# A change to a kernel

A Trainium2 kernel in Tile for eight cores. Each change is traced through the code before it is run; then its result is given, and at the end why.

## The inputs

From the reference program:

~~~python
D_MODEL = 2048
BATCH = 1
SEQ = 1024
DEPTH = 1
N_META = 16
MIX_WIDTH = D_MODEL
CONV_HEADS = 8
CONV_CH = MIX_WIDTH // 2
CONV_K = 31
POOL_WINDOWS = (2, 4, 8, 16)
POOL_GROUPS = len(POOL_WINDOWS)
POOL_CH = MIX_WIDTH - CONV_CH
POOL_GROUP_CH = POOL_CH // POOL_GROUPS
IN_COLS = 2 * CONV_CH + POOL_CH
N_EXPERT_GROUPS = 4
EXPERTS_PER_GROUP = 8
N_EXPERTS = N_EXPERT_GROUPS * EXPERTS_PER_GROUP
TOP_K = 2
EXPERT_HIDDEN = D_MODEL // 4
EXPERT_BLOCK = 128
DEEPNORM_ALPHA = (2.0 * DEPTH) ** 0.25
DEEPNORM_BETA = (8.0 * DEPTH) ** -0.25
LN_EPS = 1e-5
kernel_name = "hymba_conformer_pool_hmoe_deepnorm"
_first_inputs = setup_float32
_narrow_inputs = setup_float32
~~~

The reference program's inputs, by name, type and shape, before any split over the cores:

~~~text
x: bfloat16 [1, 1024, 2048]
meta_tokens: bfloat16 [16, 2048]
ln_in_g: bfloat16 [2048]
ln_in_b: bfloat16 [2048]
w_in: bfloat16 [1, 2048, 3072]
b_in: bfloat16 [1, 3072]
conv_w: bfloat16 [1, 31, 1, 1024]
conv_b: bfloat16 [1, 1024]
conv_ln_g: bfloat16 [1, 1024]
conv_ln_b: bfloat16 [1, 1024]
pool_w: bfloat16 [1, 4, 256, 256]
pool_b: bfloat16 [1, 4, 256]
pool_scale: bfloat16 [1, 1024]
w_out: bfloat16 [1, 2048, 2048]
b_out: bfloat16 [1, 2048]
ln_mix_g: bfloat16 [1, 2048]
ln_mix_b: bfloat16 [1, 2048]
router_group_w: bfloat16 [1, 2048, 4]
router_group_b: bfloat16 [1, 4]
router_expert_w: bfloat16 [1, 2048, 32]
router_expert_b: bfloat16 [1, 32]
w_gate: bfloat16 [1, 32, 2048, 512]
w_up: bfloat16 [1, 32, 2048, 512]
w_down: bfloat16 [1, 32, 512, 2048]
ln_ffn_g: bfloat16 [1, 2048]
ln_ffn_b: bfloat16 [1, 2048]
~~~

## The kernel

This version passes the check below. Parts that the changes do not touch are left out, as marked.

~~~python
import concourse.bass as bass
import concourse.tile as tile
from concourse import mybir
BF = mybir.dt.bfloat16
F32 = mybir.dt.float32
I32 = mybir.dt.int32
U32 = mybir.dt.uint32
ACT = mybir.ActivationFunctionType
ALU = mybir.AluOpType
GROUPS = [list(range(8))]
ALPHA = 2.0 ** 0.25
# ... lines 12 to 18 stand in the diff
        "conv_w": (None, None, None, cg),
        "conv_b": (None, cg),
# ... lines 21 to 29 stand in the diff
    shape = list(v.shape)
    shape[axis] = n
    return v.to_broadcast(shape)
def kernel(tc, ins, outs):
    nc = tc.nc
    out = outs[0]
    pid = nc.partition_id()
    half = pid // 4
    cg = pid % 4
    dram = tc.tile_pool(name="dram", bufs=1, space=bass.MemoryType.DRAM)
    arena_p = tc.tile_pool(name="arena", bufs=1)
    keep_p = tc.tile_pool(name="keep", bufs=1)
    with dram as dr, arena_p as arena, keep_p as keep:
        K = 1024
# ... lines 44 to 50 stand in the diff
        nc.scalar.dma_start(out=hx[14:30, 0, :], in_=ins["meta_tokens"][:, :])
        nc.scalar.dma_start(out=hx[0:30, 1, :], in_=ins["x"][0, 482:512, :])
        for i in range(4):
            nc.sync.dma_start(out=xt[i][:], in_=ins["x"][0, bass.ds(half * 512 + i * 128, 128), :])
        w_in = at([128, 3, 16, 256], BF, "w_in", 48 * K)
        for j in (0, 1, 2):
            for q in range(2):
                nc.sync.dma_start(
                    out=w_in[:, j, q * 8:(q + 1) * 8, :],
                    in_=ins["w_in"][0, q * 1024:(q + 1) * 1024, bass.ds(cg * 256 + j * 1024, 256)].rearrange("(k p) c -> p k c", p=128),
                )
        wo = [at([128, 4, 2048], BF, f"wo{q}", (96 + 16 * q) * K) for q in range(4)]
        ident = keep.tile([128, 128], BF, name="ident")
        nc.gpsimd.memset(ident[:], 1.0)
        nc.gpsimd.affine_select(out=ident[:], in_=ident[:], pattern=[[1, 128]], compare_op=ALU.is_equal, fill=0.0, base=0, channel_multiplier=-1)
        identf = keep.tile([128, 128], F32, name="identf")
        nc.vector.tensor_copy(identf[:], ident[:])
        ones = keep.tile([128, 128], BF, name="ones")
        nc.vector.memset(ones[:], 1.0)
        upper = keep.tile([128, 128], BF, name="upper")
# ... lines 71 to 78 stand in the diff
        nc.gpsimd.iota(iP[:], pattern=[[0, 1]], base=0, channel_multiplier=1, allow_small_or_imprecise_dtypes=True)
        tab = keep.tile([128, 8], F32, name="tab")
        for g in range(4):
            nc.vector.memset(tab[:, g:g + 1], 1.0 / (2 << g))
            nc.vector.memset(tab[:, g + 4:g + 5], 1.0 / (2 << g))
        tab2 = keep.tile([128, 8], F32, name="tab2")
        nc.vector.memset(tab2[:, 0:4], 0.0)
        nc.vector.memset(tab2[:, 4:8], 1.0)
        invw = keep.tile([128, 1], F32, name="invw")
        nc.vector.tensor_copy(invw[:], tab[:, bass.ds(pid, 1)])
        mpad = keep.tile([128, 1], F32, name="mpad")
        nc.vector.tensor_copy(mpad[:], tab2[:, bass.ds(pid, 1)])
        mixg = at([128, 2048], BF, "mixg", 24 * K)
        mixb = at([128, 2048], BF, "mixb", 28 * K)
        h1 = keep.tile([128, 2048], BF, name="h1")
        def rstd_of(pool, var, n, tag):
            r = pool.tile([128, 1], F32, name="rstd" + tag)
            t = pool.tile([128, 1], F32, name="vare" + tag)
            nc.vector.tensor_scalar(out=t[:n], in0=var, scalar1=EPS, scalar2=None, op0=ALU.add)
            nc.gpsimd.tensor_tensor(out=r[:n], in0=t[:n], in1=mhalf[:n], op=ALU.pow)
            return r
        def ln_stats(pool, src, n, tag):
            st = pool.tile([128, 4, 6], F32, name="st" + tag)
            for c in range(4):
                nc.vector.bn_stats(out=st[:n, c, :], in_=src[:n, c * 512:(c + 1) * 512])
            mv = pool.tile([128, 2], F32, name="mv" + tag)
            nc.vector.bn_aggr(out=mv[:n], in_=st[:n])
            return mv, rstd_of(pool, mv[:n, 1:2], n, tag)
        with tc.tile_pool(name="pa", bufs=1) as pa:
# ... lines 108 to 116 left out
            addrows("lig", ins["ln_in_g"][:], 16)
            addrows("lib", ins["ln_in_b"][:], 16)
            for j, nm in enumerate(("ba", "bg", "bu")):
                nc.sync.dma_start(out=rows[r0:r0 + 2, :], in_=ins["b_in"][0, bass.ds(cg * 256 + j * 1024, 256)].rearrange("(n p) -> n p", p=128))
                vec[nm] = r0
                r0 += 2
            addrows("cb", ins["conv_b"][0, :], 2)
            addrows("pb", ins["pool_b"][0, 0, :], 2)
            addrows("ps", ins["pool_scale"][0, :], 2)
            addrows("clg", ins["conv_ln_g"][0, :], 8)
            addrows("clb", ins["conv_ln_b"][0, :], 8)
            cw = pa.tile([32, 256], BF, name="cw")
            nc.scalar.dma_start(out=cw[0:31, :], in_=ins["conv_w"][0, :, 0, :])
            pw = pa.tile([128, 2, 256], BF, name="pw")
            nc.scalar.dma_start(out=pw[:], in_=ins["pool_w"][0, 0].rearrange("(k p) e -> p k e", p=128))
            cols = keep.tile([128, 64], F32, name="cols")
            cwT = pa.tile([128, 2, 32], BF, name="cwT")
            psA = tc.tile_pool(name="psA", bufs=2, space=bass.MemoryType.PSUM)
            with psA as ps:
                tp0 = ps.tile([128, 64], BF, name="tp0", tag="tp")
                nc.tensor.transpose(tp0[:], rows[:], ident[:64, :64])
                nc.vector.tensor_copy(cols[:], tp0[:])
                for ct in range(2):
                    tp1 = ps.tile([128, 32], BF, name="tp1", tag="tp")
                    nc.tensor.transpose(tp1[:, :31], cw[:31, ct * 128:(ct + 1) * 128], ident[:31, :31])
# ... lines 142 to 145 left out
                nc.vector.tensor_mul(pbs[:], cols[:, vec["pb"]:vec["pb"] + 2], cols[:, vec["ps"]:vec["ps"] + 2])
                diag = at([128, 2, 31, 128], BF, "diag", 32 * K)
                for ct in range(2):
                    nc.gpsimd.tensor_tensor(
                        out=diag[:, ct], in0=bcast(ident[:], 1, 31),
                        in1=bcast(cwT[:, ct, :31], 2, 128), op=ALU.mult)
                hsel = at([32, 2048], BF, "hsel", 132 * K)
                nc.vector.tensor_copy(hsel[:30].unsqueeze(1), hx[:30, bass.ds(half, 1), :])
                srcs = [(hsel, 30)] + [(xt[i], 128) for i in range(4)]
                for i, (t, n) in enumerate(srcs):
                    mv, rs = ln_stats(pa, t, n, f"f{i}")
                    nc.vector.tensor_scalar(out=t[:n], in0=t[:n], scalar1=mv[:n, 0:1], scalar2=rs[:n], op0=ALU.subtract, op1=ALU.mult)
                hT = at([128, 16, NT], BF, "hT", 72 * K)
                for kt in range(16):
                    tp = ps.tile([128, NT], BF, name="tpx", tag="tp")
                    ks = slice(kt * 128, (kt + 1) * 128)
                    nc.tensor.transpose(tp[:, 0:30], hsel[:30, ks], ident[:30, :30])
                    for i in range(4):
                        nc.tensor.transpose(tp[:, 30 + i * 128:158 + i * 128], xt[i][:, ks], ident[:])
                    if kt % 2 == 0:
                        nc.scalar.activation(hT[:, kt, :], tp[:], ACT.Identity, bias=col("lib", kt), scale=col("lig", kt))
                    else:
                        nc.vector.tensor_scalar(out=hT[:, kt, :], in0=tp[:], scalar1=col("lig", kt), scalar2=col("lib", kt), op0=ALU.mult, op1=ALU.add)
                NH = NT // 2
                def proj(j, ct):
                    p = ps.tile([128, 2, 512], F32, name="pj", tag="big")
                    for s in range(2):
                        for kt in range(16):
                            nc.tensor.matmul(p[:, s, :NH], lhsT=w_in[:, j, kt, ct * 128:(ct + 1) * 128],
                                             rhs=hT[:, kt, s * NH:(s + 1) * NH], start=(kt == 0), stop=(kt == 15))
# ... lines 176 to 179 left out
                for ct in range(2):
                    pg = proj(1, ct)
                    sig = pa.tile([128, 2, NH], BF, name="sig")
                    nc.scalar.activation(sig[:], pg[:, :, :NH], ACT.Sigmoid, bias=col("bg", ct))
                    pv = proj(0, ct)
                    v = pa.tile([128, NT], BF, name=f"v{ct}")
                    nc.vector.scalar_tensor_tensor(out=v[:].rearrange("p (a b) -> p a b", a=2), in0=pv[:, :, :NH], scalar=col("ba", ct), in1=sig[:], op0=ALU.add, op1=ALU.mult)
                    nc.vector.tensor_scalar(out=v[:, 0:14], in0=v[:, 0:14], scalar1=mpad[:], scalar2=None, op0=ALU.mult)
                    vt.append(v)
# ... lines 189 to 191 left out
                for ct in range(2):
                    pu = proj(2, ct)
                    u = pa.tile([128, NT], F32, name="u")
                    nc.scalar.activation(u[:].rearrange("p (a b) -> p a b", a=2), pu[:, :, :NH], ACT.Identity, bias=col("bu", ct))
                    cs = pa.tile([128, NT + 1], F32, name="cs")
                    nc.vector.memset(cs[:, 0:1], 0.0)
                    nc.vector.tensor_tensor_scan(out=cs[:, 1:NT + 1], data0=onesf[:], data1=u[:], initial=0.0, op0=ALU.mult, op1=ALU.add)
                    win = pa.tile([128, 512], F32, name="win")
                    nc.vector.tensor_tensor(out=win[:], in0=cs[:, 31:543], in1=cs[:, bass.ds(31 - wwin, 512)], op=ALU.subtract)
                    nc.vector.scalar_tensor_tensor(out=d[:, ct, :], in0=win[:], scalar=invw[:], in1=u[:, 30:], op0=ALU.mult, op1=ALU.subtract)
                for ct in range(2):
                    pc = ps.tile([128, 512], F32, name="pc", tag="c")
                    for k in range(31):
                        nc.tensor.matmul(pc[:], lhsT=diag[:, ct, k, :], rhs=vt[ct][:, k:k + 512], start=(k == 0), stop=(k == 30))
                    nc.scalar.activation(send[:, :, ct, :], pc[:].rearrange("p (s t) -> p s t", s=8), ACT.Identity, bias=col("cb", ct))
                for et in range(2):
                    pp = ps.tile([128, 512], F32, name="pp", tag="c")
                    for ct in range(2):
                        nc.tensor.matmul(pp[:], lhsT=pw[:, ct, et * 128:(et + 1) * 128], rhs=d[:, ct, :], start=(ct == 0), stop=(ct == 1))
                    nc.scalar.activation(send[:, :, 2 + et, :], pp[:].rearrange("p (s t) -> p s t", s=8), ACT.Identity, bias=pbs[:, et:et + 1], scale=col("ps", et))
            for q in range(4):
                nc.sync.dma_start(out=wo[q][:], in_=ins["w_out"][0, q * 512:(q + 1) * 512, :].rearrange("(k p) c -> p k c", p=128))
            xo = at([128, 2048], BF, "xo", 0)
            lig = at([128, 2048], BF, "ligb", 4 * K)
            lib = at([128, 2048], BF, "libb", 8 * K)
            bo = at([128, 2048], BF, "bob", 12 * K)
            res = at([128, 2048], F32, "res", 16 * K)
            nc.sync.dma_start(out=xo[0:64, :], in_=ins["x"][0, bass.ds(pid * 64, 64), :])
            nc.sync.dma_start(out=xo[64:128, :], in_=ins["x"][0, bass.ds(pid * 64 + 512, 64), :])
            nc.sync.dma_start(out=lig[:], in_=ins["ln_in_g"][:].unsqueeze(0).to_broadcast([128, 2048]))
            nc.sync.dma_start(out=lib[:], in_=ins["ln_in_b"][:].unsqueeze(0).to_broadcast([128, 2048]))
            nc.sync.dma_start(out=bo[:], in_=ins["b_out"][0:1, :].to_broadcast([128, 2048]))
            nc.sync.dma_start(out=mixg[:], in_=ins["ln_mix_g"][0:1, :].to_broadcast([128, 2048]))
            nc.sync.dma_start(out=mixb[:], in_=ins["ln_mix_b"][0:1, :].to_broadcast([128, 2048]))
            mvo, rso = ln_stats(pa, xo, 128, "o")
            nc.vector.tensor_scalar(out=res[:], in0=xo[:], scalar1=mvo[:, 0:1], scalar2=rso[:], op0=ALU.subtract, op1=ALU.mult)
            nc.gpsimd.tensor_mul(res[:], res[:], lig[:])
            nc.gpsimd.tensor_add(res[:], res[:], lib[:])
# ... lines 230 to 237 stand in the diff
                inc = cc.remote_dma_broadcast_einops(recv[:], send[:], remote_sem=s0, rearrange="R p S c t -> S p R c t")
                cc.wait_inc(s0, inc, acquire=[recv[:]])
            psB = tc.tile_pool(name="psB", bufs=1, space=bass.MemoryType.PSUM)
            with psB as ps:
                sq = at([128, 8, 128], BF, "sq", 80 * K)
                rv = recv[:].rearrange("p r c t -> p r (c t)")
                nc.vector.tensor_mul(sq[:], rv[:, :, 0:128], rv[:, :, 0:128])
                pst = ps.tile([128, 2, 128], F32, name="pst")
                rh = recv[:].rearrange("p (h g) c t -> p h g c t", h=2)
                sqh = sq[:].rearrange("p (h g) (c t) -> p h g c t", h=2, c=2)
                for w, src in enumerate((rh, sqh)):
                    for kt in range(8):
                        nc.tensor.matmul(pst[:, w, :], lhsT=ones[:], rhs=src[:, :, kt // 2, kt % 2, :], start=(kt == 0), stop=(kt == 7))
                mu = pa.tile([128, 128], F32, name="mu")
                nc.scalar.mul(mu[:], pst[:, 0, :], 1.0 / 1024)
                musq = pa.tile([128, 128], F32, name="musq")
                nc.vector.tensor_mul(musq[:], mu[:], mu[:])
                var = pa.tile([128, 128], F32, name="var")
                nc.vector.scalar_tensor_tensor(out=var[:], in0=pst[:, 1, :], scalar=1.0 / 1024, in1=musq[:], op0=ALU.mult, op1=ALU.subtract)
                nc.vector.tensor_scalar(out=var[:], in0=var[:], scalar1=0.0, scalar2=EPS, op0=ALU.max, op1=ALU.add)
                sd = pa.tile([128, 128], F32, name="sd")
                nc.scalar.activation(sd[:], var[:], ACT.Sqrt)
                rsd = pa.tile([128, 128], F32, name="rsd")
                nc.vector.reciprocal(rsd[:], sd[:])
                z = at([128, 2, 4, 2, 64], F32, "z", 72 * K)
                for h in range(2):
                    m_b = bcast(bcast(mu[:, h * 64:(h + 1) * 64], 1, 2), 1, 4)
                    r_b = bcast(bcast(rsd[:, h * 64:(h + 1) * 64], 1, 2), 1, 4)
                    nc.vector.tensor_tensor(out=z[:, h], in0=rh[:, h, :, 0:2, :], in1=m_b, op=ALU.subtract)
                    nc.vector.tensor_tensor(out=z[:, h], in0=z[:, h], in1=r_b, op=ALU.mult)
                yc = at([128, 8, 2, 64], BF, "yc", 82 * K)
                for kt in range(8):
                    nc.scalar.activation(yc[:, kt], z[:, :, kt // 2, kt % 2, :], ACT.Silu, bias=col("clb", kt), scale=col("clg", kt))
                yp = at([128, 4, 2, 2, 64], BF, "yp", 84 * K)
                for h in range(2):
                    nc.gpsimd.tensor_copy(yp[:, :, :, h, :], rh[:, h, :, 2:4, :])
                pm = [ps.tile([128, 512], F32, name=f"pm{n}") for n in range(4)]
                order = list(range(8, 16)) + list(range(8))
                for oi, kt in enumerate(order):
                    for n in range(4):
                        lhsT = yp[:, (kt - 8) // 2, kt % 2] if kt >= 8 else yc[:, kt]
                        nc.tensor.matmul(pm[n][:], lhsT=lhsT, rhs=wo[kt // 4][:, kt % 4, n * 512:(n + 1) * 512], start=(oi == 0), stop=(oi == 15))
                st = pa.tile([128, 4, 6], F32, name="stm")
                for n in range(4):
                    sl = slice(n * 512, (n + 1) * 512)
                    nc.vector.tensor_tensor(out=res[:, sl], in0=pm[n][:], in1=res[:, sl], op=ALU.add)
                    nc.vector.bn_stats(out=st[:, n, :], in_=res[:, sl])
                mvm = pa.tile([128, 2], F32, name="mvm")
                nc.vector.bn_aggr(out=mvm[:], in_=st[:])
# ... lines 287 to 296 stand in the diff
                nc.scalar.dma_start(out=rw[:, :, 4:36], in_=ins["router_expert_w"][0].rearrange("(k p) g -> p k g", p=128))
                rb = pa.tile([128, 36], BF, name="rb")
                nc.scalar.dma_start(out=rb[:, 0:4], in_=ins["router_group_b"][0:1, :].to_broadcast([128, 4]))
                nc.scalar.dma_start(out=rb[:, 4:36], in_=ins["router_expert_b"][0:1, :].to_broadcast([128, 32]))
                h1T = at([128, 16, 128], BF, "h1T", 76 * K)
                for q in range(2):
                    tq = ps.tile([128, 8, 128], BF, name="tq")
                    for k in range(8):
                        kt = q * 8 + k
                        nc.tensor.transpose(tq[:, k, :], h1[:, kt * 128:(kt + 1) * 128], ident[:])
                    nc.scalar.copy(h1T[:, q * 8:(q + 1) * 8, :], tq[:])
                plg = ps.tile([128, 36], F32, name="plg")
                for kt in range(16):
                    nc.tensor.matmul(plg[:], lhsT=h1T[:, kt, :], rhs=rw[:, kt, :], start=(kt == 0), stop=(kt == 15))
                lg = pa.tile([128, 40], F32, name="lg")
                nc.vector.memset(lg[:, 4:8], -1e30)
                nc.vector.tensor_tensor(out=lg[:, 0:4], in0=plg[:, 0:4], in1=rb[:, 0:4], op=ALU.add)
                nc.vector.tensor_tensor(out=lg[:, 8:40], in0=plg[:, 4:36], in1=rb[:, 4:36], op=ALU.add)
                gm = pa.tile([128, 8], F32, name="gm")
                gi = pa.tile([128, 8], U32, name="gi")
                nc.vector.max(out=gm[:], in_=lg[:, 0:8])
# ... lines 318 to 321 left out
                nc.vector.tensor_scalar(out=pen[:], in0=iR[:, 0:4], scalar1=gif[:], scalar2=-1e30, op0=ALU.not_equal, op1=ALU.mult)
                em = pa.tile([128, 4, 8], F32, name="em")
                nc.vector.tensor_tensor(out=em[:], in0=lg[:, 8:40].rearrange("p (a b) -> p a b", a=4), in1=bcast(pen[:], 2, 8), op=ALU.add)
                emf = em[:].rearrange("p a b -> p (a b)")
                et8 = pa.tile([128, 8], F32, name="et8")
                ei8 = pa.tile([128, 8], U32, name="ei8")
                nc.vector.max(out=et8[:], in_=emf)
                nc.vector.max_index(out=ei8[:], in_max=et8[:], in_values=emf)
                ef = pa.tile([128, 2], F32, name="ef")
                nc.vector.tensor_copy(ef[:], ei8[:, 0:2])
                ngm = pa.tile([128, 2], F32, name="ngm")
                nc.vector.tensor_scalar(out=ngm[:, 0:1], in0=gm[:, 0:1], scalar1=-1.0, scalar2=None, op0=ALU.mult)
                nc.vector.tensor_scalar(out=ngm[:, 1:2], in0=et8[:, 0:1], scalar1=-1.0, scalar2=None, op0=ALU.mult)
                eg = pa.tile([128, 4], F32, name="eg")
                gs = pa.tile([128, 1], F32, name="gs")
                nc.scalar.activation(eg[:], lg[:, 0:4], ACT.Exp, bias=ngm[:, 0:1], accum_out=gs[:])
                p2 = pa.tile([128, 1], F32, name="p2")
                nc.scalar.activation(p2[:], et8[:, 1:2], ACT.Exp, bias=ngm[:, 1:2])
                den = pa.tile([128, 1], F32, name="den")
                nc.vector.scalar_tensor_tensor(out=den[:], in0=p2[:], scalar=1.0, in1=gs[:], op0=ALU.add, op1=ALU.mult)
                g12 = pa.tile([128, 2], F32, name="g12")
                nc.vector.reciprocal(g12[:, 0:1], den[:])
# ... lines 344 to 351 stand in the diff
                GT = pa.tile([32, 128], F32, name="GT")
                nc.vector.tensor_copy(GT[:], pgt[:])
                GrT = keep.tile([32, 128], F32, name="GrT")
                with tc.collective(replica_groups=GROUPS, shared_outs=[GrT[:]], sems=1) as cc:
# ... lines 356 to 476 stand in the diff
            ev = at([128, 8, 2048], BF, "ev", 32 * K)
            with tc.collective(replica_groups=GROUPS, shared_outs=[ev[:]], sems=1) as cc:
                (s4,) = cc.sems
                inc = cc.remote_dma_broadcast_einops(ev[:], fin[:], remote_sem=s4, repeat="R p f -> S p R f")
                cc.wait_inc(s4, inc, acquire=[ev[:]])
            for h in range(2):
                nc.sync.dma_start(out=out[0, h * 512:(h + 1) * 512, :].rearrange("(r t) d -> t r d", r=8), in_=ev[h * 64:(h + 1) * 64, :, :])
~~~

## The check

Each version is built for the chip and then run in the instruction-level simulator with its race detector on. The run must end, and the outputs must be finite and agree with the reference within bounds. A version can fail by a data race, a semaphore race, a deadlock, NaN or inf, wrong values, a read of memory that it has not written, or a refusal by the build. The simulator fills memory that was never written with NaN and refuses most reads of bytes that still belong to an earlier tile. Tile gives a tile its slot at its first write; tiles of one tag take their slots in the order in which the code first writes them, while other ready work may be reordered; a deadlock over slots is found when the kernel is built.

## Change 1, to the kernel above

~~~diff
--- before.py
+++ after.py
@@ -12,7 +12,6 @@
 EPS = 1e-5
 HALO = 30
 NT = 512 + HALO
-NBLK = 2
 def input_shard_spec():
     cg = ("core_b", "hbm")
     return {
@@ -21,9 +20,6 @@
         "pool_w": (None, cg, None, None),
         "pool_b": (None, cg, None),
         "pool_scale": (None, cg),
-        "w_gate": (None, ("core_a", "core_b", "hbm"), None, None),
-        "w_up": (None, ("core_a", "core_b", "hbm"), None, None),
-        "w_down": (None, ("core_a", "core_b", "hbm"), None, None),
     }
 def bcast(ap, axis, n):
     v = ap.unsqueeze(axis)
@@ -44,7 +40,7 @@
         def at(shape, dt, name, off):
             return arena.tile(shape, dt, name=name, offset=off)
         hall = dr.tile([1024, 2048], BF, name="hall")
-        part = dr.tile([1152, 2048], BF, name="part")
+        part = [dr.tile([1024, 1024], BF, name=f"part{i}") for i in range(2)]
         xt = [at([128, 2048], BF, f"x{i}", 136 * K + 4 * K * i) for i in range(4)]
         hx = at([32, 2, 2048], BF, "hx", 152 * K)
         nc.vector.memset(hx[:, 0, :], 0.0)
@@ -71,8 +67,10 @@
         nc.gpsimd.affine_select(out=upper[:], in_=ones[:], pattern=[[1, 128]], compare_op=ALU.is_gt, fill=0.0, base=0, channel_multiplier=-1)
         mhalf = keep.tile([128, 1], F32, name="mhalf")
         nc.vector.memset(mhalf[:], -0.5)
-        it128 = keep.tile([128, 128], F32, name="it128")
-        nc.gpsimd.iota(it128[:], pattern=[[1, 128]], base=0, channel_multiplier=0, allow_small_or_imprecise_dtypes=True)
+        it256 = keep.tile([128, 256], BF, name="it256")
+        nc.gpsimd.iota(it256[:], pattern=[[1, 256]], base=0, channel_multiplier=0, allow_small_or_imprecise_dtypes=True)
+        itx = keep.tile([128, 32], F32, name="itx")
+        nc.gpsimd.iota(itx[:].rearrange("p (a b) -> p a b", a=8), pattern=[[1, 8], [8, 4]], base=0, channel_multiplier=0, allow_small_or_imprecise_dtypes=True)
         iR = keep.tile([128, 8], F32, name="iR")
         nc.gpsimd.iota(iR[:], pattern=[[1, 8]], base=0, channel_multiplier=0, allow_small_or_imprecise_dtypes=True)
         iP = keep.tile([128, 1], F32, name="iP")
@@ -230,8 +228,9 @@
             nc.vector.scalar_tensor_tensor(out=res[:], in0=res[:], scalar=ALPHA, in1=bo[:], op0=ALU.mult, op1=ALU.add)
             zt = at([128, 2048], BF, "zt", 92 * K)
             nc.gpsimd.memset(zt[:], 0.0)
-            for a in range(9):
-                nc.sync.dma_start(out=part[a * 128:(a + 1) * 128, :], in_=zt[:])
+            for hp in part:
+                for a in range(4):
+                    nc.sync.dma_start(out=hp[a * 256:(a + 1) * 256, :].rearrange("(p a) d -> p (a d)", p=128), in_=zt[:])
             recv = pa.tile([128, 8, 4, 64], BF, name="recv")
             with tc.collective(replica_groups=GROUPS, shared_outs=[recv[:]], sems=1) as cc:
                 (s0,) = cc.sems
@@ -287,10 +286,13 @@
                 rsm = rstd_of(pa, mvm[:, 1:2], 128, "m")
                 nc.vector.scalar_tensor_tensor(out=res[:], in0=res[:], scalar=mvm[:, 0:1], in1=mixg[:], op0=ALU.subtract, op1=ALU.mult)
                 nc.vector.scalar_tensor_tensor(out=h1[:], in0=res[:], scalar=rsm[:], in1=mixb[:], op0=ALU.mult, op1=ALU.add)
-                with tc.collective(replica_groups=GROUPS, shared_outs=[hall[:]], sems=1) as cc:
-                    (s1,) = cc.sems
-                    inc = cc.remote_dma_broadcast_einops(hall[:], h1[:], remote_sem=s1, repeat="R p f -> S (R p) f")
-                    cc.wait_inc(s1, inc, acquire=[hall[:]])
+                def ag_h1(q):
+                    hv = hall[:, :].rearrange("(r q) f -> r q f", r=8)[:, q * 64:(q + 1) * 64, :]
+                    with tc.collective(replica_groups=GROUPS, shared_outs=[hv], sems=1) as cc:
+                        (s1,) = cc.sems
+                        inc = cc.remote_dma_broadcast_einops(hv, h1[q * 64:(q + 1) * 64, :], remote_sem=s1, repeat="R p f -> S R p f")
+                        cc.wait_inc(s1, inc, acquire=[hv])
+                ag_h1(0)
                 rw = pa.tile([128, 16, 36], BF, name="rw")
                 with nc.allow_non_contiguous_dma("router weights"):
                     nc.scalar.dma_start(out=rw[:, :, 0:4], in_=ins["router_group_w"][0].rearrange("(k p) g -> p k g", p=128))
@@ -344,8 +346,8 @@
                 nc.vector.tensor_mul(g12[:, 1:2], g12[:, 0:1], p2[:])
                 G = pa.tile([128, 32], F32, name="G")
                 G2 = pa.tile([128, 32], F32, name="G2")
-                nc.vector.tensor_scalar(out=G[:], in0=it128[:, 0:32], scalar1=ef[:, 0:1], scalar2=g12[:, 0:1], op0=ALU.is_equal, op1=ALU.mult)
-                nc.vector.tensor_scalar(out=G2[:], in0=it128[:, 0:32], scalar1=ef[:, 1:2], scalar2=g12[:, 1:2], op0=ALU.is_equal, op1=ALU.mult)
+                nc.vector.tensor_scalar(out=G[:], in0=itx[:], scalar1=ef[:, 0:1], scalar2=g12[:, 0:1], op0=ALU.is_equal, op1=ALU.mult)
+                nc.vector.tensor_scalar(out=G2[:], in0=itx[:], scalar1=ef[:, 1:2], scalar2=g12[:, 1:2], op0=ALU.is_equal, op1=ALU.mult)
                 nc.vector.tensor_add(G[:], G[:], G2[:])
                 pgt = ps.tile([32, 128], F32, name="pgt")
                 nc.tensor.transpose(pgt[:], G[:], identf[:])
@@ -356,121 +358,200 @@
                     (s2,) = cc.sems
                     inc = cc.remote_dma_broadcast_einops(GrT[:], GT[:], remote_sem=s2, rearrange="R (S e) t -> S (R e) t", sizes={"e": 4})
                     cc.wait_inc(s2, inc, acquire=[GrT[:]])
-        with tc.tile_pool(name="pb", bufs=2) as pb, tc.tile_pool(name="psC", bufs=1, space=bass.MemoryType.PSUM) as ps:
-            slots = [0, 1, 2, 3, 4, 5, 6, 7, 8, 9, 0, 1]
-            wt = []
+                ag_h1(1)
+        with tc.tile_pool(name="pb", bufs=1) as pb, tc.tile_pool(name="psC", bufs=1, space=bass.MemoryType.PSUM) as ps:
+            S = {}
+            for i in (3, 2, 5, 0, 6, 7, 8, 1, 4):
+                S[i] = at([128, 8192], BF, f"slot{i}", 16 * i * K)
+            def load(nm, e, slot):
+                k = 4 if nm == "w_down" else 16
+                v = S[slot][:].rearrange("p (k f) -> p k f", k=k)
+                nc.sync.dma_start(out=v, in_=ins[nm][0, bass.ds(pid + 8 * e, 1)].rearrange("o (k p) f -> p (o k) f", p=128))
+                return v
+            wg, wu, wd = [None] * 4, [None] * 4, [None] * 4
+            wg[0] = load("w_gate", 0, 3)
+            wu[0] = load("w_up", 0, 2)
+            wg[1] = load("w_gate", 1, 5)
+            wu[1] = load("w_up", 1, 0)
+            wg[2] = load("w_gate", 2, 6)
+            wu[2] = load("w_up", 2, 7)
+            wg[3] = load("w_gate", 3, 8)
+            wu[3] = load("w_up", 3, 1)
+            wd[0] = load("w_down", 0, 4)
+            def small(shape, name, dt=F32):
+                return keep.tile(shape, dt, name=name)
+            pgr = ps.tile([128, 8, 4], F32, name="pgr", tag="tp", bufs=2)
+            nc.tensor.transpose(pgr[:].rearrange("p a b -> p (a b)"), GrT[:], identf[:32, :32])
+            maskf = small([128, 8, 4], "maskf")
+            nc.vector.tensor_scalar(out=maskf[:], in0=pgr[:], scalar1=0.0, scalar2=None, op0=ALU.is_gt)
+            maskb = small([128, 32], "maskb", BF)
+            nc.vector.tensor_copy(maskb[:], maskf[:].rearrange("p a b -> p (a b)"))
+            ppx = ps.tile([128, 2, 8, 4], F32, name="ppx", tag="tp", bufs=2)
+            nc.tensor.matmul(ppx[:, 1].rearrange("p a b -> p (a b)"), lhsT=ones[:], rhs=maskb[:], start=True, stop=True)
+            nc.tensor.matmul(ppx[:, 0].rearrange("p a b -> p (a b)"), lhsT=upper[:], rhs=maskb[:], start=True, stop=True)
+            tot = small([128, 4, 8], "tot")
+            nc.vector.tensor_copy(tot[:], ppx[:, 1].rearrange("p r e -> p e r"))
+            incl = small([128, 4, 9], "incl")
+            nc.vector.memset(incl[:, :, 0:1], 0.0)
             for e in range(4):
-                ws = []
-                for j, nm in enumerate(("w_gate", "w_up", "w_down")):
-                    off = slots[e * 3 + j] * 16 * K
-                    if j < 2:
-                        t = at([128, 16, 512], BF, f"{nm}{e}", off)
-                        nc.sync.dma_start(out=t[:], in_=ins[nm][0, e].rearrange("(k p) f -> p k f", p=128))
-                    else:
-                        t = at([128, 4, 2048], BF, f"{nm}{e}", off)
-                        nc.sync.dma_start(out=t[:], in_=ins[nm][0, e].rearrange("(k p) f -> p k f", p=128))
-                    ws.append(t)
-                wt.append(ws)
-            pgr = ps.tile([128, 32], F32, name="pgr", tag="tp", bufs=2)
-            nc.tensor.transpose(pgr[:], GrT[:], identf[:32, :32])
-            Gr = keep.tile([128, 8, 4], F32, name="Gr")
-            nc.vector.tensor_copy(Gr[:].rearrange("p a b -> p (a b)"), pgr[:])
-            maskf = keep.tile([128, 8, 4], F32, name="maskf")
-            nc.vector.tensor_scalar(out=maskf[:], in0=Gr[:], scalar1=0.0, scalar2=None, op0=ALU.is_gt)
-            maskb = keep.tile([128, 32], BF, name="maskb")
-            nc.vector.tensor_copy(maskb[:], maskf[:].rearrange("p a b -> p (a b)"))
-            ppx = ps.tile([128, 2, 32], F32, name="ppx", tag="tp", bufs=2)
-            nc.tensor.matmul(ppx[:, 0, :], lhsT=upper[:], rhs=maskb[:], start=True, stop=True)
-            nc.tensor.matmul(ppx[:, 1, :], lhsT=ones[:], rhs=maskb[:], start=True, stop=True)
-            tot = keep.tile([128, 8, 4], F32, name="tot")
-            nc.vector.tensor_copy(tot[:].rearrange("p a b -> p (a b)"), ppx[:, 1, :])
-            base = keep.tile([128, 9, 4], F32, name="base")
-            nc.vector.memset(base[:, 0, :], 0.0)
-            for r in range(8):
-                nc.vector.tensor_add(base[:, r + 1, :], base[:, r, :], tot[:, r, :])
-            pos = keep.tile([128, 8, 4], F32, name="pos")
-            nc.vector.tensor_tensor(out=pos[:], in0=ppx[:, 0, :].rearrange("p (a b) -> p a b", a=8), in1=base[:, 0:8, :], op=ALU.add)
-            mm = keep.tile([128, 8, 4], F32, name="mm")
-            nc.vector.tensor_scalar(out=mm[:], in0=maskf[:], scalar1=-4096.0, scalar2=4096.0, op0=ALU.mult, op1=ALU.add)
-            nc.vector.tensor_add(pos[:], pos[:], mm[:])
-            vals = keep.tile([128, 4, 8, 5], BF, name="vals")
-            nc.vector.tensor_copy(vals[:, :, :, 0], bcast(iP[:].to_broadcast([128, 8]), 1, 4))
-            nc.vector.tensor_copy(vals[:, :, :, 1], bcast(iR[:], 1, 4))
-            nc.vector.tensor_copy(vals[:, :, :, 2], Gr[:].rearrange("p r e -> p e r"))
-            nc.vector.tensor_tensor(out=vals[:, :, :, 3], in0=Gr[:].rearrange("p r e -> p e r"), in1=vals[:, :, :, 2], op=ALU.subtract)
-            nc.vector.memset(vals[:, :, :, 4], 1.0)
-            def block(e, b):
-                wg, wu, wd = wt[e]
-                oh = pb.tile([128, 8, 128], BF, name="oh")
-                pe_ = pos[:, :, e]
-                if b:
-                    pe2 = pb.tile([128, 8], F32, name="pe2")
-                    nc.vector.tensor_scalar(out=pe2[:], in0=pe_, scalar1=-128.0 * b, scalar2=None, op0=ALU.add)
-                    pe_ = pe2[:]
-                nc.vector.tensor_tensor(out=oh[:], in0=bcast(it128[:], 1, 8), in1=bcast(pe_, 2, 128), op=ALU.is_equal)
-                pix = ps.tile([128, 5], F32, name="pix", tag="tp", bufs=2)
+                nc.vector.tensor_tensor_scan(out=incl[:, e, 1:9], data0=ones[:, 0:8], data1=tot[:, e, :], initial=0.0, op0=ALU.mult, op1=ALU.add)
+            pos = small([128, 8, 4], "pos")
+            nc.vector.tensor_tensor(out=pos[:], in0=ppx[:, 0], in1=incl[:, :, 0:8].rearrange("p e r -> p r e"), op=ALU.add)
+            nc.vector.scalar_tensor_tensor(out=pos[:], in0=maskf[:], scalar=-4096.0, in1=pos[:], op0=ALU.mult, op1=ALU.add)
+            nc.vector.tensor_scalar(out=pos[:], in0=pos[:], scalar1=4096.0, scalar2=None, op0=ALU.add)
+            cnt = small([1, 4], "cnt")
+            nc.vector.tensor_copy(cnt[:], incl[0:1, :, 8])
+            cmax = small([1, 1], "cmax")
+            nc.vector.tensor_reduce(out=cmax[:], in_=cnt[:], axis=mybir.AxisListType.X, op=ALU.max)
+            cmi = small([1, 1], "cmi", I32)
+            nc.vector.tensor_scalar(out=cmi[:], in0=cmax[:], scalar1=255.0, scalar2=None, op0=ALU.add)
+            gtok = small([128, 8], "gtok")
+            nc.vector.tensor_reduce(out=gtok[:], in_=pgr[:], axis=mybir.AxisListType.X, op=ALU.add)
+            vals = small([128, 8, 5], "vals", BF)
+            nc.gpsimd.tensor_copy(vals[:, :, 0], iP[:].to_broadcast([128, 8]))
+            nc.gpsimd.tensor_copy(vals[:, :, 1], iR[:])
+            nc.gpsimd.memset(vals[:, :, 4], 1.0)
+            nc.vector.tensor_copy(vals[:, :, 2], gtok[:])
+            nc.vector.tensor_tensor(out=vals[:, :, 3], in0=gtok[:], in1=vals[:, :, 2], op=ALU.subtract)
+            xT = [pb.tile([128, 16, 256], BF, name=f"xT{e}") if e < 2 else at([128, 16, 256], BF, f"xT{e}", (128 + 8 * e) * K) for e in range(4)]
+            hb = pb.tile([128, 4, 4, 256], BF, name="hb")
+            rf = small([1, 2, 4], "rf")
+            ri = small([1, 2, 4], "ri", I32)
+            gidx = small([128, 4, 2], "gidx", U32)
+            sidx = small([128, 4, 2], "sidx", U32)
+            gate = small([128, 4, 2], "gate")
+            ET = mybir.EngineType
+            def counts():
+                nc.vector.tensor_scalar(out=rf[:, 0, :], in0=cnt[:], scalar1=1.0, scalar2=256.0, op0=ALU.max, op1=ALU.min)
+                nc.vector.tensor_scalar(out=rf[:, 1, :], in0=cnt[:], scalar1=128.0, scalar2=511.0, op0=ALU.is_gt, op1=ALU.mult)
+                nc.vector.tensor_scalar(out=rf[:, 1, :], in0=rf[:, 1, :], scalar1=1.0, scalar2=None, op0=ALU.add)
+                nc.vector.tensor_copy(ri[:], rf[:])
+            def gather(e):
+                oh = pb.tile([128, 8, 256], BF, name="oh", tag="xg", bufs=3)
                 for r in range(8):
-                    nc.tensor.matmul(pix[:], lhsT=oh[:, r, :], rhs=vals[:, e, r, :], start=(r == 0), stop=(r == 7))
-                ix = pb.tile([128, 5], F32, name="ix")
-                nc.vector.tensor_copy(ix[:], pix[:])
-                tok = pb.tile([128, 1], F32, name="tok")
-                nc.vector.scalar_tensor_tensor(out=tok[:], in0=ix[:, 1:2], scalar=128.0, in1=ix[:, 0:1], op0=ALU.mult, op1=ALU.add)
-                gidx = pb.tile([128, 1], U32, name="gidx")
-                nc.vector.tensor_copy(gidx[:], tok[:])
-                inv = pb.tile([128, 1], F32, name="inv")
-                nc.vector.tensor_scalar(out=inv[:], in0=ix[:, 4:5], scalar1=-1.0, scalar2=1.0, op0=ALU.mult, op1=ALU.add)
-                off = pb.tile([128, 1], F32, name="off")
-                nc.vector.scalar_tensor_tensor(out=off[:], in0=iP[:], scalar=1024.0, in1=inv[:], op0=ALU.add, op1=ALU.mult)
-                sidx = pb.tile([128, 1], U32, name="sidx")
-                nc.vector.tensor_tensor(out=sidx[:], in0=tok[:], in1=off[:], op=ALU.add)
-                gate = pb.tile([128, 1], F32, name="gate")
-                nc.vector.tensor_tensor(out=gate[:], in0=ix[:, 2:3], in1=ix[:, 3:4], op=ALU.add)
-                xg = pb.tile([128, 2048], BF, name="xg")
-                nc.gpsimd.indirect_dma_start(out=xg[:], out_offset=None, in_=hall[:, :], in_offset=bass.IndirectOffsetOnAxis(ap=gidx[:], axis=0))
-                xT = pb.tile([128, 16, 128], BF, name="xT")
-                for q in range(2):
-                    tq = ps.tile([128, 8, 128], BF, name="tq2", tag="tp", bufs=2)
-                    for k in range(8):
-                        kt = q * 8 + k
-                        nc.tensor.transpose(tq[:, k, :], xg[:, kt * 128:(kt + 1) * 128], ident[:])
-                    nc.vector.tensor_copy(xT[:, q * 8:(q + 1) * 8, :], tq[:])
-                pg = ps.tile([128, 4, 128], F32, name="pg")
-                pu = ps.tile([128, 4, 128], F32, name="pu")
-                for (pp, w) in ((pg, wg), (pu, wu)):
-                    for m in range(4):
-                        for kt in range(16):
-                            nc.tensor.matmul(pp[:, m, :], lhsT=w[:, kt, m * 128:(m + 1) * 128], rhs=xT[:, kt, :], start=(kt == 0), stop=(kt == 15))
-                sg = pb.tile([128, 4, 128], F32, name="sg")
-                nc.scalar.activation(sg[:], pg[:], ACT.Silu)
-                hb = pb.tile([128, 4, 128], BF, name="hb")
-                nc.vector.tensor_tensor(out=hb[:], in0=pu[:], in1=sg[:], op=ALU.mult)
-                y = pb.tile([128, 2048], BF, name="y")
-                for n in range(4):
-                    py = ps.tile([128, 512], F32, name="py", bufs=4)
-                    for k in range(4):
-                        nc.tensor.matmul(py[:], lhsT=hb[:, k, :], rhs=wd[:, k, n * 512:(n + 1) * 512], start=(k == 0), stop=(k == 3))
-                    if n % 2:
-                        nc.scalar.activation(y[:, n * 512:(n + 1) * 512], py[:], ACT.Identity, scale=gate[:])
-                    else:
-                        nc.vector.tensor_scalar(out=y[:, n * 512:(n + 1) * 512], in0=py[:], scalar1=gate[:], scalar2=None, op0=ALU.mult)
-                nc.gpsimd.indirect_dma_start(out=part[:, :], out_offset=bass.IndirectOffsetOnAxis(ap=sidx[:], axis=0), in_=y[:], in_offset=None,
-                                             oob_is_err=True, compute_op=ALU.add)
-            for e in range(4):
-                for b in range(NBLK):
-                    block(e, b)
-        with tc.tile_pool(name="pc", bufs=1) as pc:
+                    nc.vector.tensor_scalar(out=oh[:, r, :], in0=it256[:], scalar1=pos[:, r, e:e + 1], scalar2=None, op0=ALU.is_equal)
+                pix = ps.tile([128, 2, 8], F32, name="pix", tag="tp", bufs=2)
+                for b in range(2):
+                    for r in range(8):
+                        nc.tensor.matmul(pix[:, b, 0:5], lhsT=oh[:, r, b * 128:(b + 1) * 128], rhs=vals[:, r, :], start=(r == 0), stop=(r == 7))
+                ix = pb.tile([128, 2, 5], F32, name="ix", bufs=2)
+                nc.vector.tensor_copy(ix[:], pix[:, :, 0:5])
+                tok = pb.tile([128, 2], F32, name="tok", bufs=2)
+                nc.vector.scalar_tensor_tensor(out=tok[:], in0=ix[:, :, 1], scalar=128.0, in1=ix[:, :, 0], op0=ALU.mult, op1=ALU.add)
+                nc.vector.tensor_copy(gidx[:, e, :], tok[:])
+                inv = pb.tile([128, 2], F32, name="inv", bufs=2)
+                nc.vector.tensor_scalar(out=inv[:], in0=ix[:, :, 4], scalar1=-4096.0, scalar2=4096.0, op0=ALU.mult, op1=ALU.add)
+                nc.vector.tensor_tensor(out=sidx[:, e, :], in0=tok[:], in1=inv[:], op=ALU.add)
+                nc.vector.tensor_tensor(out=gate[:, e, :], in0=ix[:, :, 2], in1=ix[:, :, 3], op=ALU.add)
+                for b in range(2):
+                    xg = pb.tile([128, 2048], BF, name="xg", tag="xg", bufs=3)
+                    nc.gpsimd.indirect_dma_start(out=xg[:], out_offset=None, in_=hall[:, :], in_offset=bass.IndirectOffsetOnAxis(ap=gidx[:, e, b:b + 1], axis=0))
+                    for q in range(2):
+                        tq = ps.tile([128, 8, 128], BF, name="tq2", tag="tp", bufs=2)
+                        for k in range(8):
+                            kt = q * 8 + k
+                            nc.tensor.transpose(tq[:, k, :], xg[:, kt * 128:(kt + 1) * 128], ident[:])
+                        if q:
+                            nc.scalar.copy(xT[e][:, q * 8:(q + 1) * 8, b * 128:(b + 1) * 128], tq[:])
+                        else:
+                            nc.vector.tensor_copy(xT[e][:, q * 8:(q + 1) * 8, b * 128:(b + 1) * 128], tq[:])
+            def moe(late):
+                counts()
+                sh, sh2 = [], []
+                for e in range(4):
+                    n = nc.values_load(ri[0:1, 0, e:e + 1], engines=[ET.PE], min_val=1, max_val=256)
+                    r = nc.tensor.shape_register(e)
+                    nc.tensor.move_shape([r], [[(1, n)]])
+                    sh.append(r)
+                    n2 = nc.values_load(ri[0:1, 1, e:e + 1], engines=[ET.PE, ET.DVE, ET.Activation], min_val=1, max_val=512)
+                    regs = []
+                    for eng in (nc.tensor, nc.vector, nc.scalar):
+                        r = eng.shape_register(4 + e)
+                        eng.move_shape([r], [[(1, n2)]])
+                        regs.append(r)
+                    sh2.append(regs)
+                for e in range(4):
+                    gather(e)
+                for e in range(4):
+                    for m2 in range(2):
+                        pp = []
+                        for wx in (wg[e], wu[e]):
+                            p = ps.tile([128, 2, 256], F32, name="pgu", tag="mm", bufs=6)
+                            for mi in range(2):
+                                m = m2 * 2 + mi
+                                for kt in range(16):
+                                    o, x = p[:, mi, :], xT[e][:, kt, :]
+                                    if kt:
+                                        o, x = o.shape_from_register(sh[e]), x.shape_from_register(sh[e])
+                                    nc.tensor.matmul(o, lhsT=wx[:, kt, m * 128:(m + 1) * 128], rhs=x, start=(kt == 0), stop=(kt == 15))
+                            pp.append(p)
+                        sg = pb.tile([128, 2, 256], F32, name="sg", bufs=2)
+                        nc.scalar.activation(sg[:], pp[0][:], ACT.Silu)
+                        nc.vector.tensor_tensor(out=hb[:, e, 2 * m2:2 * m2 + 2, :], in0=pp[1][:], in1=sg[:], op=ALU.mult)
+                    if e == 0:
+                        late()
+                for h in range(2):
+                    for e in range(4):
+                        for b in range(2):
+                            yb = pb.tile([128, 1024], BF, name="yb", tag="xg", bufs=3)
+                            pe, dv, ac = sh2[e]
+                            for n in range(2):
+                                c = (2 * h + n) * 512
+                                p = ps.tile([128, 512], F32, name="py", tag="mm", bufs=6)
+                                for k in range(4):
+                                    o, x = p[:], wd[e][:, k, c:c + 512]
+                                    if b:
+                                        o, x = o.shape_from_register(pe), x.shape_from_register(pe)
+                                    nc.tensor.matmul(o, lhsT=hb[:, e, k, b * 128:(b + 1) * 128], rhs=x, start=(k == 0), stop=(k == 3))
+                                src, dst = p[:], yb[:, n * 512:(n + 1) * 512]
+                                if n:
+                                    if b:
+                                        src, dst = src.shape_from_register(ac), dst.shape_from_register(ac)
+                                    nc.scalar.activation(dst, src, ACT.Identity, scale=gate[:, e, b:b + 1])
+                                else:
+                                    if b:
+                                        src, dst = src.shape_from_register(dv), dst.shape_from_register(dv)
+                                    nc.vector.tensor_scalar(out=dst, in0=src, scalar1=gate[:, e, b:b + 1], scalar2=None, op0=ALU.mult)
+                            nc.gpsimd.indirect_dma_start(out=part[h][:, :], out_offset=bass.IndirectOffsetOnAxis(ap=sidx[:, e, b:b + 1], axis=0),
+                                                         in_=yb[:], in_offset=None, bounds_check=1023, oob_is_err=False)
+            def late():
+                wd[1] = load("w_down", 1, 3)
+                wd[2] = load("w_down", 2, 2)
+                wd[3] = load("w_down", 3, 5)
+            big = nc.values_load(cmi[0:1, 0:1], min_val=0, max_val=1279)
+            with tc.If(big > 511):
+                with tc.For_i(0, big // 256 - 1, 1):
+                    moe(late)
+                    load("w_gate", 0, 3)
+                    load("w_up", 0, 2)
+                    load("w_gate", 1, 5)
+                    nc.vector.tensor_scalar(out=cnt[:], in0=cnt[:], scalar1=-256.0, scalar2=None, op0=ALU.add)
+                    nc.vector.tensor_scalar(out=pos[:], in0=pos[:], scalar1=-256.0, scalar2=None, op0=ALU.add)
+            moe(late)
+        with tc.tile_pool(name="pc", bufs=1) as pc, tc.tile_pool(name="psD", bufs=1, space=bass.MemoryType.PSUM) as ps:
             ffng = pc.tile([128, 2048], BF, name="ffng")
             ffnb = pc.tile([128, 2048], BF, name="ffnb")
             nc.sync.dma_start(out=ffng[:], in_=ins["ln_ffn_g"][0:1, :].to_broadcast([128, 2048]))
             nc.sync.dma_start(out=ffnb[:], in_=ins["ln_ffn_b"][0:1, :].to_broadcast([128, 2048]))
-            ys = pc.tile([128, 2048], BF, name="ys")
-            with tc.collective(replica_groups=GROUPS, shared_outs=[ys[:]], shared_ins=[part[:]], sems=1) as cc:
-                (s3,) = cc.sems
-                inc = cc.remote_dma_broadcast_einops(ys[:], part[0:1024, :], remote_sem=s3, reduce="R (S t) d -> S t d", op=ALU.add)
-                cc.wait_inc(s3, inc, acquire=[ys[:]], acquire_for_writing=[part[:]])
             r2 = pc.tile([128, 2048], F32, name="r2")
-            nc.vector.scalar_tensor_tensor(out=r2[:], in0=h1[:], scalar=ALPHA, in1=ys[:], op0=ALU.mult, op1=ALU.add)
-            mv2, rs2 = ln_stats(pc, r2, 128, "z")
+            stz = pc.tile([128, 4, 6], F32, name="stz")
+            for h in range(2):
+                ys = at([128, 8, 1024], BF, f"ys{h}", (96 + 16 * h) * K)
+                with tc.collective(replica_groups=GROUPS, shared_outs=[ys[:]], shared_ins=[part[h][:]], sems=1) as cc:
+                    (s3,) = cc.sems
+                    inc = cc.remote_dma_broadcast_einops(ys[:], part[h][:, :], remote_sem=s3, rearrange="R (S t) d -> S t R d")
+                    cc.wait_inc(s3, inc, acquire=[ys[:]])
+                for n in range(2):
+                    p = ps.tile([128, 512], F32, name="psum", bufs=4)
+                    for r in range(8):
+                        nc.tensor.matmul(p[:], lhsT=ident[:], rhs=ys[:, r, n * 512:(n + 1) * 512], start=(r == 0), stop=(r == 7))
+                    c = 2 * h + n
+                    sl = slice(c * 512, (c + 1) * 512)
+                    nc.vector.scalar_tensor_tensor(out=r2[:, sl], in0=h1[:, sl], scalar=ALPHA, in1=p[:], op0=ALU.mult, op1=ALU.add)
+                    nc.vector.bn_stats(out=stz[:, c, :], in_=r2[:, sl])
+            mv2 = pc.tile([128, 2], F32, name="mv2")
+            nc.vector.bn_aggr(out=mv2[:], in_=stz[:])
+            rs2 = rstd_of(pc, mv2[:, 1:2], 128, "z")
             nc.vector.scalar_tensor_tensor(out=r2[:], in0=r2[:], scalar=mv2[:, 0:1], in1=ffng[:], op0=ALU.subtract, op1=ALU.mult)
             fin = pc.tile([128, 2048], BF, name="fin")
             nc.vector.scalar_tensor_tensor(out=fin[:], in0=r2[:], scalar=rs2[:], in1=ffnb[:], op0=ALU.mult, op1=ALU.add)
~~~

### Trace

1. The hunks in order.
   - Constants: NBLK goes. The sharding entries of `w_gate`, `w_up` and `w_down` go, so each core sees all 32 experts.
   - `part` becomes two DRAM tiles [1024, 1024].
   - `it128` becomes `it256` (BF) and `itx` [128, 32].
   - Zeroing of `part`: 2 x 4 DMAs from `zt`.
   - The gather of `h1` into `hall` is split into `ag_h1(0)` and `ag_h1(1)`, 64 rows per rank each.
   - The router one-hot compares with `itx`.
   - The expert phase is rewritten: nine 16 KiB slots S[0..8], PSUM tags "tp" (2) and "mm" (6), SBUF tag "xg" (3), register shapes, a conditional loop, and `late()`.
   - The tail: two exchanges into `ys0` and `ys1`, a sum by identity matmuls, and the last norm.

2. Does the expert numbering agree on all cores? The iota pattern `[[1, 8], [8, 4]]` gives `itx[a*4+b] = a + 8b`. Column 4a+b goes to core a as its local expert b, through `(S e)` with e = 4. `load` reads `bass.ds(pid + 8 * e, 1)`. Core 3, local 2 gives column 14, id 19, and load index 3 + 16 = 19. Consistent.

3. Is `part` wholly zeroed? Each DMA covers 256 rows of 1024, seen as 128 x 2048; a = 0 covers rows 0-255 and a = 3 covers rows 768-1023. `zt` is 128 x 2048. Complete for both halves.

4. `hall` rows: `hv` takes rows r*128 + q*64 up to +63, so q = 0 and 1 fill all 128 rows of each rank. A token number is `ix1*128 + ix0`, the same numbering. Both halves are acquired before the gathers read `hall[:, :]`.

5. Positions. `upper` gives a strict prefix and `incl[:, e, 0:8]` the total of earlier ranks. A masked entry ends at prefix - 4096 + 4096, and an unmasked one at 4096 or more, which never equals 0..255 in `it256` (exact in BF). The four local experts lie in four groups, while a token's two choices lie in one group. One core therefore sees a token at most once, and `gtok`, a sum over e, is that one gate. `vals` without an e dimension is right.

6. Loop count: cmax = 257 gives cmi = 512, the branch is taken, and 512 // 256 - 1 = 1 pass runs before the last `moe`. cmax = 256 gives 511 and no pass. Correct.

7. PSUM: "tp" 2 banks plus "mm" 6 banks make 8. `pgu` is 2 x 256 x 4 = 2048 bytes, one bank. The mi = 1 start clears the bank's bits after the mi = 0 group has ended, and data stays: the Trainium skill's PSUM page says a start clears bits over the bank and quadrants, not data. The kt = 0 matmul writes all 256 columns, so the shorter kt = 1..15 leave no unwritten column.

8. Space, with each tile rounded to 32 bytes. Arena 163840. `pb`: 16384 + 8192 + 12288 + 4096 + 256 = 41216. Printed `keep` tiles come to 8000. The sum is 213056, against 224 - 16 = 208 KiB = 212992. Unrounded it is 163840 + 41072 + 7784 = 212696, which fits. The Trainium skill's SBUF page gives the usable size only as about 208 KiB, and some lines of the pool setup are left out, so this stays a risk and not a finding.

9. Second block with few tokens. For cnt = 64, `rf[:, 1]` is 1 and py, src and dst of b = 1 are one column wide. `yb` then holds columns 0 and 512 only, and the scatter names all of `yb[:]`. Its indices are 0 + 4096, above `bounds_check=1023`, so every row is dropped. Whether the unwritten source bytes of dropped rows count as a read is not settled by the printed lines; a minor risk.

10. Slot contents before `moe`: slot 3 = w_gate 0, slot 2 = w_up 0, slot 5 = w_gate 1, slot 0 = w_up 1, slots 6/7 = expert 2, slots 8/1 = expert 3, slot 4 = w_down 0. What does `late()` overwrite, and when? It runs `wd[1] = load("w_down", 1, 3)`, `wd[2] = load("w_down", 2, 2)`, `wd[3] = load("w_down", 3, 5)`. The call stands under `if e == 0:` at the end of trip 0 of the expert loop.

11. Trip e = 0 reads `wg[0]` (slot 3) and `wu[0]` (slot 2) for m2 = 0 and 1. Then `late()` writes slots 3 and 2, which have no reader left as gate or up weights. It also writes slot 5. Slot 5 is `wg[1]`, whose first reader is trip e = 1: `for wx in (wg[e], wu[e])`.

12. Does anything protect the old bytes? `wg[1]` is a view of `S[5][:]`, and the new view comes from the same tile. Dependencies follow the order of the code: the load of w_down 3 precedes the matmuls of e = 1, so those are ordered after it. No earlier reader of w_gate 1 exists on the straight path. The matmuls therefore read w_down 3 cut as 16 x 512. This is ordered, so not a race, and the bytes are written and finite, so neither NaN nor a stale read.

13. Size of the error: on every core local expert 1 is expert pid + 8, so all eight experts of group 1 use a false gate matrix. Every token routed to group 1 gets Silu of unrelated sums times the right `pp[1]`, through the right w_down 1. Trips 2 and 3 read slots 6, 7, 8 and 1, untouched. The reload `load("w_gate", 1, 5)` after a loop pass only restores the bytes before the next `late()` destroys them again.

14. Tail: `ys0` and `ys1` lie at 96-112 and 112-128 KiB, over slots 6 and 7, whose readers are done. Each sum runs r = 0..7 with one start. `ev` at 32-64 KiB lies over slots 2 and 3, free by then. Nothing is met here.

15. Weighing: step 12 happens on every schedule and corrupts about a quarter of the tokens, beyond rounding. The space sum (step 8) would be met earlier, at the build, but rests on rounding and an approximate limit; step 9 is less likely. The forecast is finite outputs that miss the reference.

Verdict before the run: it gives wrong values (chance of passing: 4 in 100).

### Result

The version was refused by the build.

~~~text
ValueError: Not enough space for pool "pb" with 40.25 kb per partition, max_allocated=0 in MemoryType.SB. There was 40.03125 kb per partition left
Pool allocated at kernel.py:407
~~~

## Trying a fix

The message says that `pb` needs 40.25 KiB (41216 bytes) a partition and 40.03125 KiB (40992) is left: 224 bytes short. The change's `pb` tiles, rounded to 32 bytes, are two `xT` 16384, `hb` 8192, three "xg" slots 12288, two `sg` 4096, and `ix`, `tok`, `inv` in pairs 256, which is the asked total. Step 8 had this sum but held it a risk. A repair must free 224 bytes; single buffers for the three small tiles free only 128, while one `sg` frees 2048 and keeps its values in F32. The refusal hides steps 11 and 12: `late()` under `if e == 0:` puts `w_down` 3 into slot 5 before trip 1 reads `wg[1]`. It must follow trip 1, when slots 3, 2 and 5 are all spent.

~~~diff
--- before.py
+++ after.py
@@ -486,8 +486,8 @@
                                     nc.tensor.matmul(o, lhsT=wx[:, kt, m * 128:(m + 1) * 128], rhs=x, start=(kt == 0), stop=(kt == 15))
                             pp.append(p)
-                        sg = pb.tile([128, 2, 256], F32, name="sg", bufs=2)
+                        sg = pb.tile([128, 2, 256], F32, name="sg", bufs=1)
                         nc.scalar.activation(sg[:], pp[0][:], ACT.Silu)
                         nc.vector.tensor_tensor(out=hb[:, e, 2 * m2:2 * m2 + 2, :], in0=pp[1][:], in1=sg[:], op=ALU.mult)
-                    if e == 0:
+                    if e == 1:
                         late()
                 for h in range(2):
~~~

`pb` falls to 39168 bytes, 38.25 KiB, under the 40.03125 left. Each `sg` has one reader, the multiply into `hb`, so its next write waits only for that and no circle of slots forms. The late loads now follow every use of slots 3, 2 and 5 and precede the down products. The main remaining risk is step 9: the scatter names columns of `yb` that a one-column block leaves unwritten. Chance of passing: 72 in 100.

The patched version read memory that it had not written, or went out of bounds.

~~~text
concourse.bass_interp.WorkerFailure: Worker process crashed during simulation: 1 (exit code 1), 2 (exit code 1), 3 (exit code 1), 4 (exit code 1), 5 (exit code 1), 6 (exit code 1), 7 (exit code 1), 8 (exit code 1)
Worker 1 raised RuntimeError: Attempt to read data for sbuf tensor yb_3419 (id: 230) accessed memory that's potentially conflicting with
- xg_2800 (line 447, id: 219)
(The other workers' errors are in this exception's `raised`, and on stderr.)
~~~

### A second try, on top of the first

The first try cleared the space fault, since the run now reaches the scatters; step 9's risk shows next, and it is an ownership fault. The message says that a read of `yb_3419` touches bytes still belonging to `xg_2800`; both share the three slots of tag "xg". For b = 1 with at most 128 tokens, `rf[:, 1]` becomes 1, so `dst.shape_from_register` lets each of the two evacuations write one column: 2 of 1024 are `yb`'s. The `indirect_dma_start` still names `in_=yb[:]`, and the read of the source is refused although `sidx` sends those rows past `bounds_check=1023`. Blocks with b = 0 write all columns. The repair must give every byte of a b = 1 `yb` a write before the scatter. A `memset` does that and keeps the short register shapes; widening the copies would instead read unwritten columns of `py`.

~~~diff
--- before.py
+++ after.py
@@ -496,4 +496,6 @@
                             yb = pb.tile([128, 1024], BF, name="yb", tag="xg", bufs=3)
                             pe, dv, ac = sh2[e]
+                            if b:
+                                nc.vector.memset(yb[:], 0.0)
                             for n in range(2):
                                 c = (2 * h + n) * 512
~~~

Every byte of `yb` is now written when the scatter reads it. The evacuations overlap the `memset` and follow it in program order, so real values stay and the rest is a finite zero in a dropped row. No space is added. Other shortened outputs are safe: `pgu` gets all 256 columns at kt = 0, and `py` is read only as wide as it was written. A fault further on, in the tail or between the cores, remains possible. Chance of passing: 83 in 100.

The patched version passed the check.

The run passed with all three edits in place; the patched version was not run on a chip. The smaller `sg` cures the shortage and gives up the overlap of its two buffers. Moving `late()` to `e == 1` starts `w_down` 1 and 2 a trip later; no run tested it alone. The `memset` only quiets the ownership check: with at most 128 tokens every b = 1 row is dropped anyway, and with more the evacuations overwrite every column, so no zero it writes reaches `part`. Copying full width from a fully written `py` was another place to mend.

## Why change 1 failed

The first rule is that pools open together must fit in one partition, each tile padded to 32 bytes; the SBUF page gives about 208 KiB usable. Before the change `pb` held two sets of 17664 bytes, 35328 in all.

The second is that a reader of a view gets the last write before it in code order. Formerly each weight array was a tile of its own. The code wrote all loads before the matmuls, but the first write of a tile that overlapped an earlier one waited for that one's last use. Two views of one slot tile have no such guard.

The third is that a DMA source must be wholly the tile's own; `y` was always fully written.

On a chip. The build refuses this version, so no program exists and nothing reaches a chip.

The trace in hindsight. Step 8 went wrong. Its rounded sum, 213056, already exceeded 212992 by 64 bytes. The step then set the unrounded 212696 beside it, called the limit approximate and filed the result as a risk. Tile pads SBUF tiles to 32 bytes per partition, so only the rounded sum counted, and further `keep` tiles could only raise it. The `pb` figure was exact. The message leaves 160 bytes less than the step's figures imply; the printed lines do not say where those went. Step 15 should therefore have ranked the build refusal first.

Step 9 named the fault that the first try's run met, but called it minor and unsettled. The check's own text points to it: most reads of bytes that still belong to an earlier tile are refused, and that text makes no exception for dropped rows.

The fault of steps 11 to 13 stands in the code, but no run showed its wrong values. The patched version lacks it, since `late()` now follows the reads of `wg[1]`.

To carry over. When a change adds tiles to SBUF pools that are open together near the limit, add them with each tile padded to 32 bytes per partition; if the padded sum passes 224 - 16 KiB, forecast the build refusal instead of falling back on an unpadded sum. When a register shape shortens a write, compare it with what the next reader names.
